# PSUM scratch and chained ordering for the per-block state up-sweep, with the stride-32 scan coefficients staged in the constants area and expanded into PSUM just before the scan

A Trainium2 kernel in Tile, reviewed for correctness before it was run.

## The reference

~~~python
import math
import jax, jax.numpy as jnp
from jax import lax
import numpy as np
D_MODEL = 1024
BATCH = 1
SEQ = 1024
DEPTH = 1
GRID_W = 64
CTX_LEN = 256
N_MIXERS = 2
S5_GROUP = 16
S5_GROUPS = D_MODEL // S5_GROUP
S5_STATE = 64
POOL_WINDOWS = (2, 4, 8, 16)
POOL_GROUPS = len(POOL_WINDOWS)
POOL_CH = D_MODEL // POOL_GROUPS
D_FF = 4 * D_MODEL
N_S5 = (DEPTH + N_MIXERS - 1) // N_MIXERS
N_POOL = DEPTH // N_MIXERS
DT_MIN = 1e-3
DT_MAX = 1e-1
EPS = 1e-6
kernel_name = "hybrid_s5_pool_prefix_dit"
def _rmsnorm(x, g):
    xf = x.astype(jnp.float32)
    y = xf * lax.rsqrt(jnp.mean(xf * xf, axis=-1, keepdims=True) + EPS)
    return (y * g.astype(jnp.float32)).astype(x.dtype)
def _modulate(h, shift, scale):
    return h * (1 + scale) + shift
def _mlp(h, w1, b1, w2, b2):
    a = jax.nn.relu(h @ w1 + b1)
    return (a * a) @ w2 + b2
def _s5_discretize(a_re, a_im, log_dt, b_re, b_im):
    f = jnp.float32
    a_re, a_im, b_re, b_im = a_re.astype(f), a_im.astype(f), b_re.astype(f), b_im.astype(f)
    dt = jnp.exp(log_dt.astype(f))[:, None]
    da_re, da_im = a_re * dt, a_im * dt
    mag = jnp.exp(da_re)
    lb_re, lb_im = mag * jnp.cos(da_im), mag * jnp.sin(da_im)
    den = a_re * a_re + a_im * a_im
    num_re, num_im = lb_re - 1.0, lb_im
    k_re = (num_re * a_re + num_im * a_im) / den
    k_im = (num_im * a_re - num_re * a_im) / den
    bb_re = k_re[..., None] * b_re - k_im[..., None] * b_im
    bb_im = k_re[..., None] * b_im + k_im[..., None] * b_re
    return lb_re, lb_im, da_re, da_im, bb_re, bb_im
def _apply_b(ug, bb_re, bb_im):
    return (jnp.einsum('blgh,gph->blgp', ug, bb_re),
            jnp.einsum('blgh,gph->blgp', ug, bb_im))
def _diag_scan(bu_re, bu_im, da_re, da_im, reverse):
    def combine(a, b):
        n1, r1, i1 = a
        n2, r2, i2 = b
        mag = jnp.exp(n2 * da_re)
        ang = n2 * da_im
        p_re, p_im = mag * jnp.cos(ang), mag * jnp.sin(ang)
        return (n1 + n2, p_re * r1 - p_im * i1 + r2, p_re * i1 + p_im * r1 + i2)
    n = jnp.ones((1, bu_re.shape[1], 1, 1), jnp.float32)
    _, h_re, h_im = lax.associative_scan(combine, (n, bu_re, bu_im), reverse=reverse, axis=1)
    return h_re, h_im
def _readout(h_re, h_im, c_re, c_im):
    f = jnp.float32
    return (jnp.einsum('blgp,ghp->blgh', h_re, c_re.astype(f))
            - jnp.einsum('blgp,ghp->blgh', h_im, c_im.astype(f)))
def _s5_mixer(u, uc, a_re, a_im, log_dt, b_re, b_im, c_re, c_im, d_skip, glu_w, glu_b, ctx_out):
    f = jnp.float32
    bsz, n_lat, _ = u.shape
    n_ctx = uc.shape[1]
    ug = u.astype(f).reshape(bsz, n_lat, S5_GROUPS, S5_GROUP)
    ucg = uc.astype(f).reshape(bsz, n_ctx, S5_GROUPS, S5_GROUP)
    y = jnp.zeros_like(ug)
    yc = jnp.zeros_like(ucg) if ctx_out else None
    for d in range(2):
        rev = d == 1
        lb_re, lb_im, da_re, da_im, bb_re, bb_im = _s5_discretize(
            a_re[d], a_im[d], log_dt[d], b_re[d], b_im[d])
        cu_re, cu_im = _apply_b(ucg, bb_re, bb_im)
        hc_re, hc_im = _diag_scan(cu_re, cu_im, da_re, da_im, rev)
        end = 0 if rev else -1
        h0_re, h0_im = hc_re[:, end], hc_im[:, end]
        if ctx_out:
            yc = yc + _readout(hc_re, hc_im, c_re[d], c_im[d])
        lu_re, lu_im = _apply_b(ug, bb_re, bb_im)
        start = -1 if rev else 0
        lu_re = lu_re.at[:, start].add(lb_re * h0_re - lb_im * h0_im)
        lu_im = lu_im.at[:, start].add(lb_re * h0_im + lb_im * h0_re)
        h_re, h_im = _diag_scan(lu_re, lu_im, da_re, da_im, rev)
        y = y + _readout(h_re, h_im, c_re[d], c_im[d])
    def post(yy, uu):
        out = yy.reshape(uu.shape) + d_skip.astype(f) * uu.astype(f)
        z = jax.nn.gelu(out).astype(uu.dtype)
        return z * jax.nn.sigmoid(z @ glu_w + glu_b)
    return post(y, u), (post(yc, uc) if ctx_out else None)
def _window_bounds(n, w):
    t = jnp.arange(n)
    return jnp.maximum(t - w // 2, 0), jnp.minimum(t + w - w // 2, n)
def _pool_grid(xg, w, rows):
    b, n, ch = xg.shape
    g = xg.reshape(b, rows, GRID_W, ch)
    s = jnp.cumsum(jnp.cumsum(g, axis=1), axis=2)
    s = jnp.pad(s, ((0, 0), (1, 0), (1, 0), (0, 0)))
    r_lo, r_hi = _window_bounds(rows, w)
    c_lo, c_hi = _window_bounds(GRID_W, w)
    s_hi = jnp.take(s, r_hi, axis=1)
    s_lo = jnp.take(s, r_lo, axis=1)
    tot = (jnp.take(s_hi, c_hi, axis=2) - jnp.take(s_hi, c_lo, axis=2)
           - jnp.take(s_lo, c_hi, axis=2) + jnp.take(s_lo, c_lo, axis=2))
    cnt = ((r_hi - r_lo)[:, None] * (c_hi - c_lo)[None, :]).astype(jnp.float32)
    return (tot / cnt[None, :, :, None] - g).reshape(b, n, ch)
def _pool_seq(xs, w):
    n = xs.shape[1]
    s = jnp.pad(jnp.cumsum(xs, axis=1), ((0, 0), (1, 0), (0, 0)))
    lo, hi = _window_bounds(n, w)
    cnt = (hi - lo).astype(jnp.float32)[None, :, None]
    return (jnp.take(s, hi, axis=1) - jnp.take(s, lo, axis=1)) / cnt - xs
def _pool_mixer(u, pool_w, pool_scale, rows):
    uf = u.astype(jnp.float32)
    parts = []
    for gi, w in enumerate(POOL_WINDOWS):
        xg = uf[..., gi * POOL_CH:(gi + 1) * POOL_CH]
        parts.append(_pool_grid(xg, w, rows) if rows is not None else _pool_seq(xg, w))
    p = jnp.stack(parts, axis=2).astype(u.dtype)
    y = jnp.einsum('blgc,gcd->blgd', p, pool_w).reshape(u.shape)
    return y * pool_scale
def setup_inputs(seed: int = 0) -> dict:
    key = jax.random.key(seed)
    ks = jax.random.split(key, 32)
    f = jnp.float32
    G, P, H, D = S5_GROUPS, S5_STATE, S5_GROUP, D_MODEL
    def nrm(k, shape, s):
        return jax.random.normal(k, shape, f) * s
    n_idx = jnp.arange(P, dtype=f)
    return {
        "x": nrm(ks[0], (BATCH, SEQ, D), 1.0),
        "c": nrm(ks[1], (BATCH, D), 1.0),
        "ctx": nrm(ks[2], (BATCH, CTX_LEN, D), 1.0),
        "c_ctx": nrm(ks[3], (D,), 1.0),
        "ada_w": nrm(ks[4], (DEPTH, D, 6 * D), 0.5 * D ** -0.5),
        "ada_b": nrm(ks[5], (DEPTH, 6 * D), 0.02),
        "norm1_g": 1.0 + nrm(ks[6], (DEPTH, D), 0.05),
        "norm2_g": 1.0 + nrm(ks[7], (DEPTH, D), 0.05),
        "s5_a_re": -0.5 + nrm(ks[8], (N_S5, 2, G, P), 0.02),
        "s5_a_im": math.pi * n_idx + nrm(ks[9], (N_S5, 2, G, P), 0.02),
        "s5_log_dt": jax.random.uniform(ks[10], (N_S5, 2, G), f,
                                         math.log(DT_MIN), math.log(DT_MAX)),
        "s5_b_re": nrm(ks[11], (N_S5, 2, G, P, H), H ** -0.5),
        "s5_b_im": nrm(ks[12], (N_S5, 2, G, P, H), H ** -0.5),
        "s5_c_re": nrm(ks[13], (N_S5, 2, G, H, P), P ** -0.5),
        "s5_c_im": nrm(ks[14], (N_S5, 2, G, H, P), P ** -0.5),
        "s5_d": nrm(ks[15], (N_S5, D), 1.0),
        "s5_glu_w": nrm(ks[16], (N_S5, D, D), D ** -0.5),
        "s5_glu_b": nrm(ks[17], (N_S5, D), 0.02),
        "pool_w": nrm(ks[18], (N_POOL, POOL_GROUPS, POOL_CH, POOL_CH), POOL_CH ** -0.5),
        "pool_scale": 1.0 + nrm(ks[19], (N_POOL, D), 0.05),
        "mlp_w1": nrm(ks[20], (DEPTH, D, D_FF), D ** -0.5),
        "mlp_b1": nrm(ks[21], (DEPTH, D_FF), 0.02),
        "mlp_w2": nrm(ks[22], (DEPTH, D_FF, D), D_FF ** -0.5),
        "mlp_b2": nrm(ks[23], (DEPTH, D), 0.02),
        "final_g": 1.0 + nrm(ks[24], (D,), 0.05),
    }
def reference(x, c, ctx, c_ctx, ada_w, ada_b, norm1_g, norm2_g,
              s5_a_re, s5_a_im, s5_log_dt, s5_b_re, s5_b_im, s5_c_re, s5_c_im,
              s5_d, s5_glu_w, s5_glu_b, pool_w, pool_scale,
              mlp_w1, mlp_b1, mlp_w2, mlp_b2, final_g):
    n_tok = x.shape[1]
    rows = n_tok // GRID_W
    last_ctx_reader = ((DEPTH - 1) // N_MIXERS) * N_MIXERS
    silu_c = jax.nn.silu(c)
    silu_cc = jax.nn.silu(c_ctx)
    h_ctx = ctx
    for i in range(DEPTH):
        ctx_in = i <= last_ctx_reader
        ctx_out = i < last_ctx_reader
        j = i // N_MIXERS
        mod = silu_c @ ada_w[i] + ada_b[i]
        sh1, sc1, g1, sh2, sc2, g2 = jnp.split(mod[:, None, :], 6, axis=-1)
        xn = _modulate(_rmsnorm(x, norm1_g[i]), sh1, sc1)
        if ctx_in:
            mod_c = silu_cc @ ada_w[i] + ada_b[i]
            csh1, csc1, cg1, csh2, csc2, cg2 = jnp.split(mod_c, 6)
            cn = _modulate(_rmsnorm(h_ctx, norm1_g[i]), csh1, csc1)
        if i % N_MIXERS == 0:
            y, yc = _s5_mixer(xn, cn, s5_a_re[j], s5_a_im[j], s5_log_dt[j],
                              s5_b_re[j], s5_b_im[j], s5_c_re[j], s5_c_im[j],
                              s5_d[j], s5_glu_w[j], s5_glu_b[j], ctx_out)
        else:
            y = _pool_mixer(xn, pool_w[j], pool_scale[j], rows)
            yc = _pool_mixer(cn, pool_w[j], pool_scale[j], None) if ctx_out else None
        x = x + g1 * y
        x = x + g2 * _mlp(_modulate(_rmsnorm(x, norm2_g[i]), sh2, sc2),
                          mlp_w1[i], mlp_b1[i], mlp_w2[i], mlp_b2[i])
        if ctx_out:
            h_ctx = h_ctx + cg1 * yc
            h_ctx = h_ctx + cg2 * _mlp(_modulate(_rmsnorm(h_ctx, norm2_g[i]), csh2, csc2),
                                       mlp_w1[i], mlp_b1[i], mlp_w2[i], mlp_b2[i])
    return _rmsnorm(x, final_g)
_drawn_inputs = setup_inputs
def setup_inputs(seed=0):
    import zlib
    import numpy as np
    out = dict(_drawn_inputs(seed))
    spreads = {}
    factors = {'ctx': 8.0,
     'c_ctx': 8.0,
     'norm1_g': 8.0,
     's5_a_re': 8.0,
     's5_log_dt': 2.743,
     's5_b_re': 3.328,
     's5_b_im': 3.302,
     's5_c_re': 3.281,
     's5_c_im': 3.147,
     's5_glu_b': 8.0,
     'mlp_b1': 6.183,
     'mlp_b2': 8.0}
    for name, (base, spread) in spreads.items():
        noise = np.random.default_rng([zlib.crc32(name.encode()), seed]).standard_normal(out[name].shape)
        drawn = base * np.exp(spread * noise) if base else spread * noise
        out[name] = __import__('jax').numpy.asarray(drawn.astype(out[name].dtype))
    for name, factor in factors.items():
        out[name] = (out[name] * factor).astype(out[name].dtype)
    return out
~~~

## The kernel before

This version passed the check below.

Parts that the change does not touch are left out, as marked.

~~~python
from contextlib import ExitStack
import concourse.bass as bass
import concourse.tile as tile
from concourse import mybir
from concourse._compat import with_exitstack
F32 = mybir.dt.float32
F32R = mybir.dt.float32r
AF = mybir.ActivationFunctionType
OP = mybir.AluOpType
D = 1024
NT = 1024
NC = 256
G = 64
EPS = 1e-6
PI = 3.141592653589793
TWO_PI_1 = 6.28125
TWO_PI_2 = 0.0019350051879882812
TWO_PI_3 = 3.0199159819567796e-07
MAGIC = 12582912.0
NPOW = 11
_W = [("id", 128), ("one", 1), ("hpi", 1), ("cc", 16), ("adab", 48), ("n1g", 8), ("n2g", 8),
      ("fg", 8), ("glub", 8), ("b1", 32), ("b2", 8), ("dg", 64), ("ex", NPOW),
      ("sel", 128), ("are", 64), ("aim", 64), ("ldt", 64)]
CO = {}
_o = 0
# ... lines 26 to 28 left out
NCST = _o
R3 = 776
NR3 = 11776
AHEAD = 2
M8AT = 35
PRE = 27
KSTEP = (1, 6, 12, 20, 31)
POOL_FILL = 2
DVE_E = ((0, 0), (0, 1), (1, 0), (1, 1), (2, 0))
@with_exitstack
def kernel_body(ctx, tc, cst, bc, x, xl, ada_w, glu_w, w1, w2, out):
    nc = tc.nc
    V, S, P, PE, SP = nc.vector, nc.scalar, nc.gpsimd, nc.tensor, nc.sync
    sp = ctx.enter_context(tc.tile_pool(name="sb", bufs=1))
    pp = ctx.enter_context(tc.tile_pool(name="ps", bufs=1, space=bass.MemoryType.PSUM))
    dp = ctx.enter_context(tc.tile_pool(name="dr", bufs=1, space=bass.MemoryType.DRAM))
    ctx.enter_context(tc.manual_schedule())
    T = sp.tile([128, R3 + NR3], F32, name="T")
    UT = sp.tile([128, 2560], F32, name="UT")
    GX = sp.tile([128, 1024], F32, name="GX", tag="gw")
    X0 = sp.tile([128, 3584], F32, name="X0", tag="r0")
    X1 = sp.tile([128, 16896], F32, name="X1", tag="r1")
    E2 = [sp.tile([128, 2048], F32, name=f"E2_{j}", tag=f"r2_{j}") for j in range(8)]
    PS = pp.tile([128, 4096], F32, name="PS")
    DX = dp.tile([8, 128 * 1280], F32, name="DX")
    DY = dp.tile([8, 128 * 1024], F32, name="DY")
    KD = dp.tile([8, 128 * 1024], F32, name="KD")
    def vw(ap, *dims):
        if len(dims) == 1:
            return ap
        names = "abcdef"[:len(dims)]
        return ap.rearrange("p (%s) -> p %s" % (" ".join(names), " ".join(names)),
                            **{names[i]: dims[i] for i in range(len(dims))})
    def size(dims):
        n = 1
        for d in dims:
            n *= d
        return n
    def at(tile_, off, *dims):
        return vw(tile_[:, off:off + size(dims)], *dims)
    def sb(off, *dims):
        assert R3 + off + size(dims) <= R3 + NR3
        return at(T, R3 + off, *dims)
    def bank(i, n=512, o=0):
        return PS[:, 512 * i + o:512 * i + o + n]
    def split(hi, lo, src, eng=V):
        S.copy(hi, src)
        eng.tensor_tensor(lo, src, hi.bitcast(F32), op=OP.subtract)
    def C(name, *dims):
        o, k = CO[name]
        return at(T, o, *(dims or (k,)))
    wo = [NCST]
    def small(*dims):
        o = wo[0]
        wo[0] += size(dims)
        assert wo[0] <= R3, wo[0]
        return at(T, o, *dims)
    ident, one, hpi, adab = C("id"), C("one"), C("hpi"), C("adab")
    BR, BI, S1, S2, S3 = 0, 1024, 2048, 3072, 4096
    PG, PT = 5120, 6656
    ETM = 8192
    SG = 10752
    XU = 6656
# ... lines 92 to 102 left out
    selg = sb(SG, 8, 16, 8)
    P.tensor_copy(selg, vw(ident, 8, 16)[:, :, :, None].to_broadcast([128, 8, 16, 8]))
    sc = small(8, 2)
    ang, dre, kk, tb = (at(E2[i], 0, 64, NPOW) for i in range(4))
    pwr, pwi = at(E2[2], 704, 64, NPOW), at(UT, 576, 64, NPOW)
    KT = 0
    dt, dre1, dim1 = (at(UT, KT + 64 * i, 64) for i in range(3))
    exb = C("ex")[:, None, :].to_broadcast([128, 64, NPOW])
    ssq = bank(1, 160)
    sqt = [at(E2[5], 0, 1280), at(E2[6], 0, 1280), at(E2[7], 0, 1280), at(X0, 2048, 1280)]
# ... lines 113 to 115 left out
    def sum_squares(j):
        a = vw(sqt[sqb[j]], 8, 160)
        for g in range(8):
            PE.matmul(ssq, C("sel"), a[:, g], start=(j, g) == (0, 0), stop=(j, g) == (7, 7))
    S.activation(dt, C("ldt"), AF.Exp)
    S.activation(sc, C("cc", 8, 2), AF.Exp, scale=-1.0)
    V.tensor_tensor(dim1, C("aim"), dt, op=OP.mult)
    V.tensor_tensor(dre1, C("are"), dt, op=OP.mult)
    V.tensor_tensor(ang, dim1[:, :, None].to_broadcast([128, 64, NPOW]), exb, op=OP.mult)
    V.tensor_tensor(dre, dre1[:, :, None].to_broadcast([128, 64, NPOW]), exb, op=OP.mult)
    S.activation(dre, dre, AF.Exp)
    V.tensor_scalar(kk, ang, 1.0 / (2 * PI), MAGIC, op0=OP.mult, op1=OP.add)
    V.tensor_scalar(kk, kk, MAGIC, None, op0=OP.subtract)
    for c in (TWO_PI_1, TWO_PI_2, TWO_PI_3):
        V.scalar_tensor_tensor(ang, kk, -c, ang, op0=OP.mult, op1=OP.add)
# ... lines 131 to 134 left out
    for j in (0, 2):
# ... lines 136 to 138 left out
        sum_squares(j)
    V.tensor_scalar(sc, sc, 1.0, None, op0=OP.add)
    V.reciprocal(sc, sc)
    V.tensor_tensor(sc, sc, C("cc", 8, 2), op=OP.mult)
    are, aim = C("are"), C("aim")
    q = [at(UT, KT + 192 + 64 * i, 64) for i in range(6)]
    V.tensor_tensor(q[1], are, are, op=OP.mult)
    V.tensor_tensor(q[2], aim, aim, op=OP.mult)
    V.tensor_tensor(q[1], q[1], q[2], op=OP.add)
    V.reciprocal(q[1], q[1])
    V.tensor_tensor(pwi, dre, tb, op=OP.mult)
    V.tensor_tensor(pwr, dre, kk, op=OP.mult)
    pt = [sb(PT + 512 * i, 64, 8) for i in range(3)]
    pg = [sb(PG + 512 * i, 64, 8) for i in range(3)]
    fw, bw = slice(0, 64), slice(64, 128)
    for i, pw in ((0, pwr), (1, pwi)):
        S.copy(pt[i][fw], pw[fw, :, 8:0:-1])
        S.copy(pt[i][bw], pw[bw, :, 1:9])
    for j in range(4, 8):
        squares(j)
        sum_squares(j)
    V.tensor_scalar(q[0], pwr[:, :, 1], 1.0, None, op0=OP.subtract)
    V.tensor_tensor(q[3], pwi[:, :, 1], aim, op=OP.mult)
    V.tensor_tensor(q[2], q[0], are, op=OP.mult)
    V.tensor_tensor(q[4], pwi[:, :, 1], are, op=OP.mult)
    V.tensor_tensor(q[2], q[2], q[3], op=OP.add)
    V.tensor_tensor(q[3], q[0], aim, op=OP.mult)
    V.tensor_tensor(q[2], q[2], q[1], op=OP.mult)
    V.tensor_tensor(q[4], q[4], q[3], op=OP.subtract)
    V.tensor_tensor(q[3], q[4], q[1], op=OP.mult)
    for i, pw in ((0, pwr), (1, pwi)):
        S.copy(pg[i][fw], pw[fw, :, 0:8])
        S.copy(pg[i][bw], pw[bw, :, 7::-1])
    br, bi, bd_, bs = (sb(o, 64, 16) for o in (BR, BI, S1, S2))
    def b_bar(a, b):
        gs = slice(a, b)
        n = b - a
        kre, kim = (q[i][:, gs, None].to_broadcast([128, n, 16]) for i in (2, 3))
        t1, t2 = (at(E2[4], 704 * i, n, 16) for i in range(2))
        V.tensor_tensor(t1, br[:, gs], kre, op=OP.mult)
        V.tensor_tensor(t2, bi[:, gs], kim, op=OP.mult)
        V.tensor_tensor(bd_[:, gs], bi[:, gs], kre, op=OP.mult)
        V.tensor_tensor(bi[:, gs], br[:, gs], kim, op=OP.mult)
        V.tensor_tensor(br[:, gs], t1, t2, op=OP.subtract)
        V.tensor_tensor(bi[:, gs], bi[:, gs], bd_[:, gs], op=OP.add)
        V.tensor_tensor(bs[:, gs], br[:, gs], bi[:, gs], op=OP.add)
        V.tensor_tensor(bd_[:, gs], bi[:, gs], br[:, gs], op=OP.subtract)
    b_bar(20, 64)
    V.tensor_tensor(pt[2], pt[0], pt[1], op=OP.add)
    b_bar(0, 20)
    LR = [PS[:, o:o + 64] for o in (2048, 2240)]
    LI = [vw(PS[:, o + 64:o + 192], 64, 2) for o in (2048, 2240)]
    L32 = vw(PS[:, 2560:2816], 2, 32, 2, 2)
    LP = {}
    def pool_transitions():
        o = CO["ldt"][0]
        for n, j, c in ((0, POOL_FILL, at(T, o, 24)), (1, POOL_FILL, at(T, o + 24, 24)), (1, 0, small(24))):
            gs = slice(8 * j, 8 * j + 8)
            lr, li = c[:, 0:8], vw(c[:, 8:24], 8, 2)
            P.tensor_copy(lr, pwr[:, gs, 8 + n])
            P.tensor_scalar(li[:, :, 0], pwi[:, gs, 8 + n], -1.0, None, op0=OP.mult)
            P.tensor_copy(li[:, :, 1], pwi[:, gs, 8 + n])
            LP[n, j] = lr, li
    def transitions():
        for n in range(2):
            li = pwi[:, :, 8 + n]
            V.tensor_copy(LR[n], pwr[:, :, 8 + n])
            V.tensor_scalar(LI[n][:, :, 0], li, -1.0, None, op0=OP.mult)
            V.tensor_copy(LI[n][:, :, 1], li)
        l32 = L32.rearrange("p a g k c -> p (a g) k c")
        V.tensor_copy(l32[:, :, 0], pwr[:, :, 10:11].to_broadcast([128, 64, 2]))
        V.tensor_copy(l32[:, :, 1, 0], pwi[:, :, 10])
        V.tensor_scalar(l32[:, :, 1, 1], pwi[:, :, 10], -1.0, None, op0=OP.mult)
        V.tensor_tensor(pg[2], pg[0], pg[1], op=OP.add)
    nev = [0]
    def e_products(j, hlf):
        eng, tm = (V, at(UT, 0, 5, 512)) if (j, hlf) in DVE_E else (P, sb(ETM, 5, 512))
        er, ei, t = (vw(tm[:, i], 4, 16, 8) for i in (2 * hlf, 2 * hlf + 1, 4))
        gs = slice(8 * j + 4 * hlf, 8 * j + 4 * hlf + 4)
        sh = [128, 4, 16, 8]
        pr, pi, ps_ = (v[:, gs, None].to_broadcast(sh) for v in pt)
        b, d, s = (v[:, gs, :, None].to_broadcast(sh) for v in (br, bd_, bs))
        eng.tensor_tensor(ei, ps_, b, op=OP.mult)
        eng.tensor_tensor(t, pi, s, op=OP.mult)
        eng.tensor_tensor(er, ei, t, op=OP.subtract)
        eng.tensor_tensor(t, pr, d, op=OP.mult)
        eng.tensor_tensor(ei, ei, t, op=OP.add)
        return er, ei
    def e_turn(j, hlf, er, ei):
        for pr_ in range(2):
            b = bank(2 + nev[0] % 2)
            nev[0] += 1
            for gg in range(2):
                g = 2 * pr_ + gg
                for c, e in ((0, er), (1, ei)):
                    PE.transpose(b[:, 128 * (2 * gg + c):128 * (2 * gg + c) + 128],
                                 e[:, g].rearrange("p h t -> p (h t)"), ident)
            S.copy(at(E2[j], 256 * (4 * hlf + 2 * pr_), 512), b)
    def cond1(k):
        for s in range(4):
            PE.matmul(bank(0)[32 * s:32 * s + 2], sc[:, k, :], aw[k][:, 512 * s:512 * s + 512], start=k == 0, stop=k == 7)
    row = at(E2[7], 0, 2048)
    pool_e = {}
    def pool_products(j, hlf):
        pool_e[j, hlf] = e_products(j, hlf)
    R = bank(5, 160, 256)
    v_, r_, t_ = (at(GX, 160 * i, 160) for i in range(3))
# ... lines 246 to 253 left out
    def scale_x(j):
        xv = xu(j, 8, 160)
        V.tensor_tensor(xv, xv, R[:, None].to_broadcast([128, 8, 160]), op=OP.mult)
    tp = {}
    def dve_products(j, hlf):
        tp[j, hlf] = e_products(j, hlf)
    def turn_e(j, hlf):
        e_turn(j, hlf, *(tp if (j, hlf) in DVE_E else pool_e)[j, hlf])
    pool_transitions()
    transitions()
# ... lines 264 to 297 left out
    BD, KS = PT, PT + 768
# ... lines 299 to 304 left out
    def aw2(n):
        if n in C2X:
            return at(GX, 0, 1024)
        if n >= C2C and n % 3 == C2C % 3:
            return at(X0, 2048, 1024)
        return sb(AW2[n % 2 if n < C2C else (n - C2C) % 3 - 1], 1024)
    def load_aw2(n, eng=SP):
        if n < 32:
            part, k = 2 + n // 8, n % 8
            eng.dma_start(out=aw2(n), in_=ada_w[128 * k:128 * k + 128, 1024 * part:1024 * part + 1024])
    def cond2_next():
# ... lines 316 to 320 left out
        for s in range(4):
            PE.matmul(bank(7)[32 * s:32 * s + 1, 0:256], sc[:, k, 0:1], aw2(n)[:, 256 * s:256 * s + 256], start=k == 0, stop=k == 7)
        late.extend([n + 2] if n + 2 <= C2C else [n + 2, n + 3] if n + 2 == C2C + 1 else [n + 3])
        if k < 7:
            return
# ... lines 326 to 329 left out
    def cond2_turn():
        part, rw = turns.pop(0)
        for j in range(8):
            PE.transpose(bank(0)[:, 8 * part + j:8 * part + j + 1], rw[:, 128 * j:128 * j + 128], ident[0:1, 0:1])
    def cond2_mods():
        for part in range(2, 6):
            m = small(8)
            V.tensor_tensor(m, bank(0, 8, 8 * part), adab[:, 8 * part:8 * part + 8], op=OP.add)
            mods.append(m)
    mb = vw(bank(7, 32), 16, 2)
    for j in range(16):
        PE.transpose(mb[:, j], row[0:2, 128 * j:128 * j + 128], ident[0:2, 0:2])
    md = small(16, 2)
    sh1, a1 = md[:, 0:8], md[:, 8:16]
    scale_x(2)
    turn_e(1, 1)
    V.tensor_tensor(md, mb, adab[:, 0:16, None].to_broadcast([128, 16, 2]), op=OP.add)
    V.scalar_tensor_tensor(a1, a1, 1.0, C("n1g")[:, :, None].to_broadcast([128, 8, 2]), op0=OP.add, op1=OP.mult)
    mup = vw(bank(6, 256), 8, 32)
    for g in range(8):
        PE.matmul(mup[:, g], selg[:, g].rearrange("p h t -> p (h t)"), md.rearrange("p a b -> p (a b)"), start=True, stop=True)
    mu = at(T, CO["sel"][0], 8, 2, 8, 2)
    load_aw2(0)
    load_aw2(1)
    S.copy(mu, vw(bank(6, 256), 8, 2, 8, 2))
    turn_e(5, 0)
    pool_products(6, 0)
    scale_x(3)
    dve_products(2, 0)
    def mod_lat(j, g):
        xv = xu(j)[:, g, :, 16:80]
        S.activation(xv, xv, AF.Identity, scale=mu[:, g, 1, j, 0:1], bias=mu[:, g, 0, j, 0:1])
    def mod_ctx(j):
        xv = xu(j)[:, :, :, 0:16]
        sc_, sh_ = (mu[:, :, i, j, 1:2][:, :, :, None].to_broadcast([128, 8, 2, 16]) for i in (1, 0))
        return [lambda: V.tensor_tensor(xv, xv, sc_, op=OP.mult), lambda: V.tensor_tensor(xv, xv, sh_, op=OP.add)]
    def save_u(j):
        SP.dma_start(out=DX[j].rearrange("(p c) -> p c", p=128), in_=xu(j, 1280))
    CT = at(X0, 0, 64, 2, 2, 14)
    LT = at(X1, 0, 64, 2, 2, 66)
    sbk = (0, 1, 6)
    def step(out_, src, n, gs, ta, tb_, eng=V):
        sh = list(out_.shape)
        lr, li = (LR[n][:, gs], LI[n][:, gs]) if eng is V else LP[n, gs.start // 8]
        lr, li = lr[:, :, None, None].to_broadcast(sh), li[:, :, :, None].to_broadcast(sh)
        ops = [lambda: eng.tensor_tensor(ta, src, lr, op=OP.mult),
               lambda: eng.tensor_tensor(tb_, src[:, :, ::-1], li, op=OP.mult),
               lambda: eng.tensor_tensor(out_, out_, ta, op=OP.add),
               lambda: eng.tensor_tensor(out_, out_, tb_, op=OP.add)]
        return ops if eng is V else [ops[i] for i in (0, 2, 1, 3)]
    def woven(*streams):
        streams = [list(q) for q in streams]
        n = max(map(len, streams))
        for i in range(n):
            for q in streams:
                if i < len(q):
                    q[i]()
    ns = [0]
    def states(j, g):
        e, uj = at(E2[j], 0, 8, 2, 128), xu(j)
        b = bank(sbk[ns[0] % 3], 320).rearrange("p (c f s) -> p c f s", c=2, f=2)
        ns[0] += 1
        for c in range(2):
            PE.matmul(b[0:64, c], e[:, g, c, 0:64], uj[:, g], start=True, stop=True)
            PE.matmul(b[64:128, c, :, 16:80], e[:, g, c, 64:128], uj[:, g, ::-1, 16:80][:, :, ::-1], start=True, stop=True)
            PE.matmul(b[64:128, c, :, 0:16], e[:, g, c, 64:128], uj[:, g, ::-1, 0:16][:, :, ::-1], start=True, stop=True)
        S.copy(LT[:, 8 * j + g], b[:, :, ::-1, 14:80])
        S.copy(CT[:, 8 * j + g], b[:, :, ::-1, 0:14])
    def ups(j, a, b):
        n, gs = b - a, slice(8 * j + a, 8 * j + b)
        la, lb = LT[:, gs, :, 1], LT[:, gs, :, 0]
        t = (at(UT, 0, n, 2, 66), at(UT, 1056, n, 2, 66))
        return step(lb, la, 0, gs, *t) + step(lb[:, :, :, 1::2], lb[:, :, :, 0::2], 1, gs, *(v[:, :, :, 0:33] for v in t))
    def ups_ctx(j):
        gs = slice(8 * j, 8 * j + 8)
        ca, cb = CT[:, gs, :, 1], CT[:, gs, :, 0]
        u = (at(UT, 2112, 8, 2, 14), at(UT, 2336, 8, 2, 14))
        return step(cb, ca, 0, gs, *u) + step(cb[:, :, :, 1::2], cb[:, :, :, 0::2], 1, gs, *(v[:, :, :, 0:7] for v in u))
    cr, cd, cs = (sb(o, 64, 16) for o in (S3, S1, S2))
    def gt(j):
        return at(E2[j], 0, 8, 2, 128)
    def start_readout_tables():
        P.tensor_tensor(sb(S2, 1024), sb(S3, 1024), sb(ETM, 1024), op=OP.add)
        P.tensor_tensor(sb(S1, 1024), sb(S3, 1024), sb(ETM, 1024), op=OP.subtract)
        make_g(0)
        P.memset(sb(BD, 768), 0.0)
        make_g(1)
    def make_g(j):
        for hlf in range(2):
            gs = slice(8 * j + 4 * hlf, 8 * j + 4 * hlf + 4)
            gl = slice(4 * hlf, 4 * hlf + 4)
            sh = [128, 4, 16, 8]
            pr, pi, ps_ = (v[:, gs, None].to_broadcast(sh) for v in pg)
            c, d, s = (v[:, gs, :, None].to_broadcast(sh) for v in (cr, cd, cs))
            k1, t = (at(GX, 512 * i, 4, 16, 8) for i in range(2))
            o = [gt(j)[:, gl, i] for i in range(2)]
            k1f, tf = (at(GX, 512 * i, 4, 128) for i in range(2))
            P.tensor_tensor(k1, ps_, c, op=OP.mult)
            P.tensor_tensor(t, pi, s, op=OP.mult)
            P.tensor_tensor(o[0], k1f, tf, op=OP.subtract)
            P.tensor_tensor(t, pr, d, op=OP.mult)
            P.tensor_tensor(o[1], tf, k1f, op=OP.subtract)
    def ksr(j, o, *dims):
        r = 32 + 64 * (j % 2)
        return sb(KS + o, *dims)[r:r + 16]
    def k_blocks(j):
        bd = sb(BD, 8, 2, 48)
        gs = slice(8 * j, 8 * j + 8)
        for c, b_ in ((0, br), (1, bi)):
            S.copy(bd[0:64, :, c, 32:48], b_[0:64, gs])
            S.copy(bd[64:128, :, c, 0:16], b_[64:128, gs])
# ... lines 441 to 446 left out
    def k_evac(j, hlf):
        bv = bank((2, 3)[hlf]).rearrange("p (g h t) -> p g t h", g=4, t=8)
        gh = slice(4 * hlf, 4 * hlf + 4)
        S.copy(ksr(j, 0, 8, 15, 16)[:, gh, 0:8], bv[0:16])
        S.copy(ksr(j, 0, 8, 15, 16)[:, gh, 8:15], bv[32:48, :, 1:8])
        S.copy(ksr(j, 1920, 8, 16)[:, gh], bv[32:48, :, 0])
    def k_finish(j, eng=V):
        k0, kf, dj = ksr(j, 0, 8, 15, 16)[:, :, 7], ksr(j, 1920, 8, 16), ksr(j, 2048, 8, 16)
        eng.tensor_tensor(dj, ident[32:48, None, 32:48].to_broadcast([16, 8, 16]),
                        C("dg")[32:48, 8 * j:8 * j + 8, None].to_broadcast([16, 8, 16]), op=OP.mult)
        eng.tensor_tensor(kf, kf, dj, op=OP.add)
        eng.tensor_tensor(k0, k0, kf, op=OP.add)
# ... lines 459 to 461 left out
    for g in range(8):
        mod_lat(0, g)
    woven(mod_ctx(0))
    save_u(0)
    turn_e(2, 0)
    for j in range(4, 8):
        scale_x(j)
    woven(mod_ctx(1))
    turn = {(0, 2): ((4, 1),), (0, 6): ((6, 0),), (1, 3): ((5, 1),), (1, 7): ((7, 0),), (2, 5): ((6, 1),), (3, 3): ((7, 1),)}
    more = {(4, 1): (5, 1), (6, 0): (7, 0), (5, 1): (6, 1), (6, 1): (7, 1)}
    turned = False
    KAT = (5, 6, 7)
    hooks = {}
    for i, j in enumerate(KAT):
        for g, fs in ((0, [(k_blocks, i)]), (2, [(k_mm, i, 0)]), (3, [(k_evac, i, 0)]), (5, [(k_mm, i, 1)]), (6, [(k_evac, i, 1)])):
            hooks[j, g] = [lambda f=f: f[0](*f[1:]) for f in fs]
    C2AT = [(j, g) for j in range(8) for g in ((3, 7) if j < 3 else (7,) if j == 3 else (1, 4, 6))]
    for j in range(8):
        for g in range(8):
            states(j, g)
            for g_ in [g] if j < 6 else range(2 * g, 2 * g + 2) if j == 6 and g < 4 else []:
                mod_lat(j + 1, g_)
            if j + 1 < 8 and g == (7 if j < 6 else 3):
                save_u(j + 1)
            for f_ in hooks.get((j, g), ()):
                f_()
            while late and (late[0] != 6 or turned):
                load_aw2(late.pop(0), S)
            for e_ in turn.get((j, g), ()):
                turn_e(*e_)
                if e_ in more:
                    pool_products(*more[e_])
                if e_ == (7, 0):
                    SP.dma_start(out=sb(ETM, 1024), in_=bc[:, 3072:4096])
                if e_ == (7, 1):
                    turned = True
                    start_readout_tables()
            if (j, g) in C2AT:
                cond2_next()
        mc = mod_ctx(j + 2) if j + 2 < 8 else []
        if j == 0:
            woven(ups(j, 0, 4), mc)
            woven(ups(j, 4, 8), ups_ctx(j))
        else:
            woven(mc + ups_ctx(j), ups(j, 0, 8))
        if j in KAT:
            k_finish(KAT.index(j))
        if 2 < j < 7:
            make_g(j - 1)
    make_g(6)
    make_g(7)
    m3 = at(UT, 0, 2, 32, 2)
    m12 = [vw(bank(i, 128), 32, 2, 2) for i in (1, 6)]
    def slot(i):
        return CT[:, :, :, 0, i] if i < 14 else LT[:, :, :, 0, i - 14]
    M8, HC, YT, UO = 0, 2048, 6656, (10496, 9216)
    YE, G0R = 2048, 3072
    def load_u(j):
        SP.dma_start(out=sb(UO[j % 2], 1280), in_=DX[j].rearrange("(p c) -> p c", p=128))
    def load_m8(j):
        SP.dma_start(out=at(X0, 1024 * (j % 2), 1024), in_=KD[j].rearrange("(p c) -> p c", p=128))
    def turn_m8(j):
        src = at(X0, 1024 * (j % 2), 8, 8, 16)
        dst = sb(M8 + 1024 * (j % 2), 8, 16, 8)
        if j <= POOL_FILL:
            S.copy(dst, src.rearrange("p g t h -> p g h t"))
        else:
            P.tensor_copy(dst, src.rearrange("p g t h -> p g h t"))
    def load_g0(k):
        SP.dma_start(out=at(X0, G0R, 2, 256), in_=glu_w.rearrange("(k p) n -> p k n", p=128)[:, k:k + 2, 0:256])
    def fill_fours(j, a=0, b=8, q0=0, q1=32, eng=None):
        eng = eng or (P if j == POOL_FILL else V)
        gs, n = slice(8 * j + a, 8 * j + b), q1 - q0
        x_ = LT[:, gs, :, 0]
        t = [at(GX, 0, b - a, 2, n)] * 2 if eng is P else [at(UT, 512 * i, b - a, 2, n) for i in range(2)]
        return step(x_[:, :, :, 2 * q0 + 2:2 * q1 + 1:2], x_[:, :, :, 2 * q0 + 1:2 * q1:2], 1, gs, *t, eng)
    for q in range(1, 40):
        if q - 8 in KSTEP[:-1]:
            k_finish(3 + KSTEP.index(q - 8))
        if q in KSTEP:
            j = 3 + KSTEP.index(q)
            k_blocks(j)
            for hlf in range(2):
                k_mm(j, hlf)
                k_evac(j, hlf)
        if q % 3 == 0:
            cond2_next()
        while late:
            load_aw2(late.pop())
        if turns and q % 3 == 2:
            cond2_turn()
        if q == M8AT:
            turn_m8(0)
            turn_m8(1)
        if q == PRE + 7:
            woven(fill_fours(0, q1=PRE, eng=P))
        if q == 12:
            for i in range(2):
                load_m8(i)
            load_g0(0)
        for hf in range(2):
            p = slot(2 * q - 1)[:, 32 * hf:32 * hf + 32]
            V.tensor_tensor(m12[hf], p[:, :, None].to_broadcast([128, 32, 2, 2]), L32[:, hf], op=OP.mult)
        for hf in range(2):
            V.tensor_tensor(m3[:, hf], m12[hf][:, :, 1, ::-1], slot(2 * q + 1)[:, 32 * hf:32 * hf + 32], op=OP.add)
        for hf in range(2):
            V.tensor_tensor(slot(2 * q + 1)[:, 32 * hf:32 * hf + 32], m12[hf][:, :, 0], m3[:, hf], op=OP.add)
    while turns:
        cond2_turn()
    assert nc2[0] == 32
    zs = []
    warm = small(1)
    def zt(j):
        return vw(zs[j][:, :], 2, 1024)
    def hc_t(j):
        return sb(HC + 2048 * (j % 2), 8, 2, 2, 64)
    def lat(j, f, a=0, b=8):
        return LT[:, 8 * j + a:8 * j + b, :, 1 - f, 2 - f:66 - f]
    def hc_copy(j, f, a=0, b=8):
        hc, s_ = hc_t(j)[:, a:b], lat(j, f, a, b)
        S.copy(hc[0:64, :, :, 1 - f], s_[0:64])
        S.copy(hc[64:128, :, :, f], s_[64:128, :, :, ::-1])
    def fill_pairs(j, a=0, b=8):
        gs = slice(8 * j + a, 8 * j + b)
        t = [at(UT, 1024 * i, b - a, 2, 64) for i in range(2)] if j != POOL_FILL else [at(GX, 0, 8, 2, 64)] * 2
        return step(lat(j, 0, a, b), lat(j, 1, a, b), 0, gs, *t, V if j != POOL_FILL else P)
    def ybank(j, hlf):
        return bank((7, 5, 6)[(2 * j + hlf) % 3])
# ... lines 590 to 596 left out
    def readout(j, hlf):
# ... lines 598 to 608 left out
        ye = at(X0, YE + 512 * hlf, 4, 128)
        S.copy(ye, vw(b, 4, 128))
        SP.dma_start(out=DY[j].rearrange("(g p c) -> p g c", g=8, p=128)[:, 4 * hlf:4 * hlf + 4], in_=ye)
    def load_y(j):
        SP.dma_start(out=sb(YT + 1024 * (j % 2), 1024), in_=DY[j].rearrange("(p c) -> p c", p=128))
    def act(j):
        yt = sb(YT + 1024 * (j % 2), 1024)
        S.activation(yt, yt, AF.Gelu_apprx_tanh)
        zs.append(sp.tile([128, 2048], F32R, name=f"z_{j}", tag=f"r2_{j}"))
        z = zt(j)
        S.copy(z[:, 0], yt)
        (V if j > 4 else P).tensor_tensor(z[:, 1], yt, z[:, 0].bitcast(F32), op=OP.subtract)
    def mm3(o, wt, xt, start, stop):
        PE.matmul(o, wt[0], xt[0], start=start, stop=False)
        PE.matmul(o, wt[0], xt[1], start=False, stop=False)
        PE.matmul(o, wt[1], xt[0], start=False, stop=stop)
    halves = [slice(0, 512), slice(512, 1024)]
    def gate01_w(k):
        raw = at(X0, G0R, 2, 256)[:, k % 2]
# ... lines 628 to 632 left out
    def gate01(k):
        w, z = at(GW0, 512 * (k % 2), 2, 256), zt(k)
        for a, b in ((0, 0), (1, 0), (0, 1)):
            for d in range(2):
                for hf, hs_ in enumerate(halves):
                    PE.matmul(bank(2 * d + hf), w[:, a, 128 * d:128 * d + 128], z[:, b, hs_],
                              start=k == 0 and not a + b, stop=k == 7 and b == 1)
# ... lines 640 to 643 left out
    load_m8(3)
    woven(fill_fours(POOL_FILL))
    woven(fill_pairs(POOL_FILL))
    GW0 = sp.tile([128, 1024], F32R, name="GW0", tag="gw")
    for i in range(AHEAD):
        readout_u(i // 2, i % 2)
    woven(fill_fours(0, q0=PRE))
    for a in (0, 4):
        hc_copy(0, 1, a, a + 4)
        woven(fill_pairs(0, a, a + 4))
        hc_copy(0, 0, a, a + 4)
    cond2_mods()
    g1, sh2, a2, g2 = mods
    g2b2 = small(8)
    V.scalar_tensor_tensor(a2, a2, 1.0, C("n2g"), op0=OP.add, op1=OP.mult)
    V.tensor_tensor(g2b2, g2, C("b2"), op=OP.mult)
    def raw_gw(k):
        return at(UT, 768 * (k % 5), 768) if k % 5 < 3 else at(X0, 768 * (k % 5 - 3), 768)
    def load_gw(k):
        SP.dma_start(out=raw_gw(k), in_=glu_w[128 * k:128 * k + 128, 256:1024])
# ... lines 664 to 666 left out
    for j in range(9):
        if j + 1 < 8:
            if j == 0:
                woven(fill_fours(1, 0, 4))
                hc_copy(1, 1, 0, 4)
                turn_m8(2)
                woven(fill_pairs(1, 0, 4))
            elif j + 1 != POOL_FILL:
                woven(fill_fours(j + 1))
                hc_copy(j + 1, 1)
                woven(fill_pairs(j + 1))
        if j == 7:
            W = sp.tile([128, 16896], F32R, name="W", tag="r1")
# ... lines 680 to 689 left out
        if j == 0:
            S.activation(warm, one, AF.Gelu_apprx_tanh)
        elif j + 1 == POOL_FILL:
            for f in (1, 0):
                hc_copy(j + 1, f, 0, 4)
        elif j + 1 < 8:
            hc_copy(j + 1, 0)
        if j < 8:
            readout(j, 1)
            load_y(j)
        if j == 0:
            hc_copy(1, 0, 0, 4)
            woven(fill_fours(1, 4, 8))
            hc_copy(1, 1, 4, 8)
            woven(fill_pairs(1, 4, 8))
            hc_copy(1, 0, 4, 8)
        if j + 1 == POOL_FILL:
# ... lines 707 to 710 left out
        if j:
            for i in (4, 5) if j == 1 else (j + 4,):
                if i < 8:
                    load_m8(i)
# ... lines 715 to 725 left out
    A = sp.tile([128, 3584], F32R, name="A", tag="r0")
    acc = sb(0, 8, 1024)
    ss = at(UT, 2048, 512)
    ring = [[sb(10240 + 512 * i, 512) for i in range(3)] + [at(UT, 512 * i, 512) for i in range(4)]]
    nt = [0]
    def tmp():
        nt[0] += 1
        return ring[0][nt[0] % len(ring[0])]
    for d in range(8):
        S.dma_start(out=acc[:, d], in_=xl[128 * d:128 * d + 128])
    def gate(b, d, hf, k):
        w, z, ds_ = gw[k], zt(k), slice(128 * d - 256, 128 * d - 128)
        mm3(b, (w[:, 0, ds_], w[:, 1, ds_]), (z[:, 0, halves[hf]], z[:, 1, halves[hf]]), k == 0, k == 7)
    raw = sb(8192, 2048), at(UT, 0, 2048)
    def wpart(i):
        return at(W, 4096 * i, 4096)
    def raw1(b):
        return vw(raw[b > 1], 8, 256)
    def load_w1(b):
        SP.dma_start(out=raw1(b), in_=w1.rearrange("(k p) f -> p k f", p=128)[:, :, 256 * b:256 * b + 256])
    def load_w2(b):
        SP.dma_start(out=vw(raw[0], 2, 1024), in_=w2.rearrange("(k p) f -> p k f", p=128)[:, 2 * b:2 * b + 2])
    def w1s(b):
        return vw(wpart((3, 1)[b % 2]), 2, 8, 256)
    def w2s(b):
        return vw(wpart((0, 2)[b % 2]), 2, 2, 1024)
    def split_w1(b):
        split(w1s(b)[:, 0], w1s(b)[:, 1], raw1(b))
    def split_w2(b, eng=V):
        split(w2s(b)[:, 0], w2s(b)[:, 1], vw(raw[0], 2, 1024), eng)
    zf = {}
    def z_sum(d, hf):
# ... lines 758 to 766 left out
    def sq_sum(toks):
        n, o = toks.stop - toks.start, toks.start % 512
        return ss if n == 512 else sb(8192 + o, n)
    def sum_sq(d, toks, eng=None):
        n, ss = toks.stop - toks.start, sq_sum(toks)
        if d == 0:
            S.activation(ss, acc[:, d, toks], AF.Square)
        else:
            sq = tmp()[:, 0:n]
            S.activation(sq, acc[:, d, toks], AF.Square)
            (eng or P).tensor_tensor(ss, ss, sq, op=OP.add)
    def gate_outs(units, hf, sq=True):
        for i in range(len(units) + 1):
            if i == 0:
                z_sum(units[0][0], hf)
            if i + 1 < len(units):
                z_sum(units[i + 1][0], hf)
            if i < len(units):
                gate_out(bank(units[i][1]), units[i][0], hf)
            if i and sq:
# ... lines 787 to 805 left out
    def norm_rows(r, b, toks=halves[0]):
        n = toks.stop - toks.start
        for c in range(n // 128):
            PE.matmul(bank(b, 128, 128 * c), r[:, c:c + 1].to_broadcast([128, 128]), ident, start=True, stop=True)
        return bank(b, n)
    def norm2(ds, hf, rb, eng=V):
        hs_, xn = halves[hf], {}
        def first(d):
            xn[d] = tmp()
            V.tensor_tensor(xn[d], acc[:, d, hs_], rb, op=OP.mult)
            S.activation(xn[d], xn[d], AF.Identity, scale=a2[:, d:d + 1], bias=sh2[:, d:d + 1])
        for d in ds[:2]:
            first(d)
# ... lines 819 to 830 left out
    for k in range(8):
        if k in (3, 7):
            gate01(k if k == 7 else 6)
        for d in range(2, 6):
            gate(bank(2 + d), d, 0, k)
# ... lines 836 to 865 left out
    def m1_mm(b, f, hf, ks=range(8)):
        o = bank((2, 0, 1, 3)[na[0] % 4])
        w, fs = w1s(b), slice(128 * f, 128 * f + 128)
        for k in ks:
            z = zt(k)
# ... lines 871 to 874 left out
    def m1_out(b, f, o):
        r = tmp()
        a = at(A, 1024 * (na[0] % 4), 2, 512) if na[0] % 4 < 3 else at(GW0, 0, 2, 512)
        na[0] += 1
        S.activation(r, o, AF.Relu, bias=C("b1")[:, 2 * b + f:2 * b + f + 1])
# ... lines 880 to 882 left out
    def m2_(b, toks, ds, aa, o_=0):
        w = w2s(b)
        n = toks.stop - toks.start
        ts = slice(o_, o_ + n)
        for f in range(2):
            for d in ds:
                ds_ = slice(128 * d, 128 * d + 128)
                mm3(bank(4 + d % 4, n), (w[:, 0, f, ds_], w[:, 1, f, ds_]), (aa[f][:, 0, ts], aa[f][:, 1, ts]), f == 0, f == 1)
        for d in ds:
            o = acc[:, d, toks]
            V.scalar_tensor_tensor(o, bank(4 + d % 4, n), g2[:, d:d + 1], o, op0=OP.mult, op1=OP.add)
    def m2_sq(b, toks, ds, aa, o_=0, eng=None):
        for d in ds:
            m2_(b, toks, [d], aa, o_)
# ... lines 897 to 916 left out
    aa = {}
    for i, (b, hf) in enumerate(order[:-1]):
        if i == 1:
            oo = {}
            for n in range(16):
                if n == 3:
                    r_, *_ = norm_cols(7)
                elif n == 9:
                    rb = norm_rows(r_, 2)
                na[0] += n // 8
# ... lines 927 to 943 left out
            next_w2(1)
        else:
            aa[b, hf] = [m1_(b, f, hf) for f in range(2)]
        if b == 2:
# ... lines 948 to 952 left out
        if i == 2:
            next_w1(2)
        elif i == 3:
            next_w2(2)
        elif b > 1 and hf == 0 and b < 15:
            next_w1(b + 1)
            next_w2(b + 1)
    first, toks = halves[0], (slice(512, 768), slice(768, 1024))
    m2_sq(15, first, range(5), aa[15, 0], eng=V)
    ab = [m1_(15, 0, 1)]
# ... lines 963 to 981 left out
    for d in range(8):
        m2_sq(15, toks[1], [d], ab, 256)
        last(d, first, rb)
        if d == 2:
            r_ = next(n1)
        elif d > 2:
            next(n1, 0)
    rb = norm_rows(r_, 3, toks[0])
# ... lines 990 to 1007 left out
def _layout(i):
# ... lines 1009 to 1020 left out
    ex = np.tile(np.array(list(range(9)) + [16, 32], f), (128, 1))
    tok = np.arange(128) % 8
    sel = (tok[:, None] == tok[None]).astype(f)
    dg = np.tile(np.asarray(i["s5_d"])[0].reshape(G, 16).T, (8, 1))
# ... lines 1025 to 1035 left out
_INS = ["cst", "bc", "x", "xl", "ada_w", "glu_w", "w1", "w2"]
def kernel(**inputs):
# ... lines 1038 to 1045 left out
    for name in _INS:
        a = _np.ascontiguousarray(laid[name])
        arrays[f"in_{name}_dram"] = a
        args.append(nc.dram_tensor(f"in_{name}_dram", a.shape, _mybir.dt.from_np(a.dtype), kind="ExternalInput").ap())
    args.append(nc.dram_tensor("out_0_dram", (D, NT), _mybir.dt.float32, kind="ExternalOutput").ap())
# ... lines 1051 to 1056 left out
~~~

## The change

The up-sweep over each block's latent and context states is rewritten as five pieces whose products go to two PSUM scratch regions, TA and TB, instead of UT. The pieces are chained so that the next piece's first product issues between the current piece's two adds. To free PSUM, `states` rotates over two banks instead of three. The expanded L32 table is no longer built early: its real and imaginary parts wait in constant columns that the discretisation has finished with, and `scan_transitions` expands them right before the scan.

~~~diff
--- before.py
+++ after.py
@@ -188,8 +188,10 @@
     b_bar(0, 20)
     LR = [PS[:, o:o + 64] for o in (2048, 2240)]
     LI = [vw(PS[:, o + 64:o + 192], 64, 2) for o in (2048, 2240)]
     L32 = vw(PS[:, 2560:2816], 2, 32, 2, 2)
+    TA, TB = 2432, 2960
+    L32R, L32I = C("are"), C("aim")
     LP = {}
     def pool_transitions():
         o = CO["ldt"][0]
         for n, j, c in ((0, POOL_FILL, at(T, o, 24)), (1, POOL_FILL, at(T, o + 24, 24)), (1, 0, small(24))):
@@ -204,13 +206,16 @@
             li = pwi[:, :, 8 + n]
             V.tensor_copy(LR[n], pwr[:, :, 8 + n])
             V.tensor_scalar(LI[n][:, :, 0], li, -1.0, None, op0=OP.mult)
             V.tensor_copy(LI[n][:, :, 1], li)
+        V.tensor_copy(L32R, pwr[:, :, 10])
+        V.tensor_copy(L32I, pwi[:, :, 10])
+        V.tensor_tensor(pg[2], pg[0], pg[1], op=OP.add)
+    def scan_transitions():
         l32 = L32.rearrange("p a g k c -> p (a g) k c")
-        V.tensor_copy(l32[:, :, 0], pwr[:, :, 10:11].to_broadcast([128, 64, 2]))
-        V.tensor_copy(l32[:, :, 1, 0], pwi[:, :, 10])
-        V.tensor_scalar(l32[:, :, 1, 1], pwi[:, :, 10], -1.0, None, op0=OP.mult)
-        V.tensor_tensor(pg[2], pg[0], pg[1], op=OP.add)
+        V.tensor_copy(l32[:, :, 0], L32R[:, :, None].to_broadcast([128, 64, 2]))
+        V.tensor_copy(l32[:, :, 1, 0], L32I)
+        V.tensor_scalar(l32[:, :, 1, 1], L32I, -1.0, None, op0=OP.mult)
     nev = [0]
     def e_products(j, hlf):
         eng, tm = (V, at(UT, 0, 5, 512)) if (j, hlf) in DVE_E else (P, sb(ETM, 5, 512))
         er, ei, t = (vw(tm[:, i], 4, 16, 8) for i in (2 * hlf, 2 * hlf + 1, 4))
@@ -366,9 +371,9 @@
     def save_u(j):
         SP.dma_start(out=DX[j].rearrange("(p c) -> p c", p=128), in_=xu(j, 1280))
     CT = at(X0, 0, 64, 2, 2, 14)
     LT = at(X1, 0, 64, 2, 2, 66)
-    sbk = (0, 1, 6)
+    sbk = (0, 1)
     def step(out_, src, n, gs, ta, tb_, eng=V):
         sh = list(out_.shape)
         lr, li = (LR[n][:, gs], LI[n][:, gs]) if eng is V else LP[n, gs.start // 8]
         lr, li = lr[:, :, None, None].to_broadcast(sh), li[:, :, :, None].to_broadcast(sh)
@@ -386,26 +391,37 @@
                     q[i]()
     ns = [0]
     def states(j, g):
         e, uj = at(E2[j], 0, 8, 2, 128), xu(j)
-        b = bank(sbk[ns[0] % 3], 320).rearrange("p (c f s) -> p c f s", c=2, f=2)
+        b = bank(sbk[ns[0] % 2], 320).rearrange("p (c f s) -> p c f s", c=2, f=2)
         ns[0] += 1
         for c in range(2):
             PE.matmul(b[0:64, c], e[:, g, c, 0:64], uj[:, g], start=True, stop=True)
             PE.matmul(b[64:128, c, :, 16:80], e[:, g, c, 64:128], uj[:, g, ::-1, 16:80][:, :, ::-1], start=True, stop=True)
             PE.matmul(b[64:128, c, :, 0:16], e[:, g, c, 64:128], uj[:, g, ::-1, 0:16][:, :, ::-1], start=True, stop=True)
         S.copy(LT[:, 8 * j + g], b[:, :, ::-1, 14:80])
         S.copy(CT[:, 8 * j + g], b[:, :, ::-1, 0:14])
-    def ups(j, a, b):
-        n, gs = b - a, slice(8 * j + a, 8 * j + b)
-        la, lb = LT[:, gs, :, 1], LT[:, gs, :, 0]
-        t = (at(UT, 0, n, 2, 66), at(UT, 1056, n, 2, 66))
-        return step(lb, la, 0, gs, *t) + step(lb[:, :, :, 1::2], lb[:, :, :, 0::2], 1, gs, *(v[:, :, :, 0:33] for v in t))
-    def ups_ctx(j):
+    def ups(j):
+        def piece(out_, src, n, a, b):
+            sh = list(out_.shape)[1:]
+            return step(out_, src, n, slice(8 * j + a, 8 * j + b), *(vw(PS[:, o:o + size(sh)], *sh) for o in (TA, TB)))
         gs = slice(8 * j, 8 * j + 8)
-        ca, cb = CT[:, gs, :, 1], CT[:, gs, :, 0]
-        u = (at(UT, 2112, 8, 2, 14), at(UT, 2336, 8, 2, 14))
-        return step(cb, ca, 0, gs, *u) + step(cb[:, :, :, 1::2], cb[:, :, :, 0::2], 1, gs, *(v[:, :, :, 0:7] for v in u))
+        la, lb, ca, cb = LT[:, gs, :, 1], LT[:, gs, :, 0], CT[:, gs, :, 1], CT[:, gs, :, 0]
+        return [piece(lb[:, 0:4], la[:, 0:4], 0, 0, 4), piece(lb[:, 4:8], la[:, 4:8], 0, 4, 8), piece(cb, ca, 0, 0, 8),
+                piece(lb[:, :, :, 1::2], lb[:, :, :, 0::2], 1, 0, 8), piece(cb[:, :, :, 1::2], cb[:, :, :, 0::2], 1, 0, 8)]
+    def chained(pieces, between=()):
+        between = list(between)
+        pieces[0][0]()
+        for i, (_, m2, a1, a2) in enumerate(pieces):
+            m2()
+            a1()
+            if i + 1 < len(pieces):
+                pieces[i + 1][0]()
+            elif between:
+                between.pop(0)()
+            a2()
+        for f in between:
+            f()
     cr, cd, cs = (sb(o, 64, 16) for o in (S3, S1, S2))
     def gt(j):
         return at(E2[j], 0, 8, 2, 128)
     def start_readout_tables():
@@ -498,13 +514,9 @@
                     start_readout_tables()
             if (j, g) in C2AT:
                 cond2_next()
         mc = mod_ctx(j + 2) if j + 2 < 8 else []
-        if j == 0:
-            woven(ups(j, 0, 4), mc)
-            woven(ups(j, 4, 8), ups_ctx(j))
-        else:
-            woven(mc + ups_ctx(j), ups(j, 0, 8))
+        chained(ups(j), mc)
         if j in KAT:
             k_finish(KAT.index(j))
         if 2 < j < 7:
             make_g(j - 1)
@@ -534,8 +546,9 @@
         gs, n = slice(8 * j + a, 8 * j + b), q1 - q0
         x_ = LT[:, gs, :, 0]
         t = [at(GX, 0, b - a, 2, n)] * 2 if eng is P else [at(UT, 512 * i, b - a, 2, n) for i in range(2)]
         return step(x_[:, :, :, 2 * q0 + 2:2 * q1 + 1:2], x_[:, :, :, 2 * q0 + 1:2 * q1:2], 1, gs, *t, eng)
+    scan_transitions()
     for q in range(1, 40):
         if q - 8 in KSTEP[:-1]:
             k_finish(3 + KSTEP.index(q - 8))
         if q in KSTEP:
~~~

## The check

The check is the build for the chip, then a run in the instruction-level simulator with its race detector on. The run must end, and the outputs must be finite and agree with the reference within bounds. The ways it can end:

A. it passes
B. a data race: two accesses to the same memory (SBUF, PSUM or DRAM) that nothing orders, a PSUM bank conflict among them
C. a semaphore race: a wait that different increments can meet, or an increment or clear that is not ordered with a wait and can change what the wait sees
D. deadlock or hang: instructions wait on each other for ever, whether the build finds the cycle, the simulator stops, or the run times out
E. NaN or inf turns up in an output or on the way
F. wrong values: finite, but they differ from the reference by more than the check allows
G. a read of memory that was never written or still holds another tile's data, or an access out of bounds
H. the build refuses the kernel: no space, an operand or instruction that the hardware rules do not allow, or a check of the builder such as low-precision accumulation
I. the chip stops the program with an error

## The review, before the run

**PSUM scratch regions.** The largest pieces are [4, 2, 66] and [8, 2, 33], both 528 columns.
- TA is 2432..2959 and TB is 2960..3487, so they touch banks 4, 5 and 6.
- LI[1] ends at 2304 + 128 = 2432, so LR and LI survive.
- TA covers L32 (2560..2815), which is why its expansion moved.
- TA and TB cover R (2816..2975). R's last readers are the `scale_x(j)` calls for j = 4..7, issued on Vector before the main loop. Safe.
- Bank 6 is dropped from `sbk`. `mup` is drained by `S.copy(mu, ...)` before the loop, and m12 comes after it. In the visible loop code PE uses banks 0, 1, 2, 3 and 7. No conflict found.

**PSUM operand rules.** `ta = src * lr` has one PSUM input, and so do `tb_ = src * li` and `out_ + ta`. All elements are fp32. The Trainium skill's "Advanced Engine Details and Errata" allows one instruction to read several PSUM banks, so crossing from bank 4 to bank 5 is not a concern in itself.

**`chained` order.** Each trip runs m2, a1, the next m1, then a2.
- The next m1 overwrites TA after a1 has read it. The next m2 overwrites TB after a2.
- Piece 3 reads `lb`, finished by pieces 0 and 1. Piece 4 reads `cb`; piece 2's a2 is issued before piece 3's m2, well ahead of it.
- Both `mod_ctx` lambdas run, in order.

**Two-bank `states`.** PE waits on the copies out of the same bank. This costs time only.

**Staging L32R and L32I: the place that deserves the least trust.** `L32R, L32I = C("are"), C("aim")` are written in `transitions()` and read in `scan_transitions()`, after the whole main loop. The question is who else owns those columns in between.
- `_W` lists `("sel", 128), ... ("are", 64), ("aim", 64), ("ldt", 64)` consecutively. With s = CO["sel"][0], `are` is s+128..s+191 and `aim` is s+192..s+255 (the packing loop is hidden, but nothing else is plausible).
- `mu = at(T, CO["sel"][0], 8, 2, 8, 2)` spans 8·2·8·2 = 256 columns, s..s+255. It therefore covers all of `are` and `aim` as well as `sel`.
- `S.copy(mu, vw(bank(6, 256), 8, 2, 8, 2))` comes after `transitions()` and before the scan. It replaces every L32R and L32I value.

The order is well synchronised and the bytes are initialised, so no race or unwritten read is reported. Before the change, L32 went straight from pwr and pwi into PSUM, so nothing needed `are` or `aim` by then. The pool coefficients escape because they sit in `ldt` and in a `small(24)` of their own.

**Effect in numbers.** L32R becomes mu for g = 4, 5, and L32I becomes mu for g = 6, 7. Each 32-column block of mu is 16 shift entries followed by 16 scale entries `a1 = (1 + sc) * n1g`, alternating latent and context. State groups 16..31 and 48..63 therefore get a1 for both the real and the imaginary part.
- norm1_g is about 8, so the latent multiplier has modulus about 8·√2 ≈ 11.
- c_ctx is scaled by 8, so silu has rms near 5.7 and the context `sc` has deviation near 2.8. Context a1 values reach tens, and moduli of 30 or more are common.
- The scan `for q in range(1, 40)` applies the multiplier 39 times in sequence. 11^39 is about 1e40 and 30^39 is about 1e57, against an fp32 limit of 3.4e38. Tiny dt makes the initial states small, perhaps 1e-8, but the context columns still overflow by many orders.

The states become inf. The complex add then forms inf − inf = NaN, and the readout matmuls, GLU and MLP spread it over the channels. The correct multiplier has modulus at most about 1, so finite but wrong output is the less likely symptom.

**Chances.** A 4%, B 3%, C 1%, D 1%, E 73%, F 15%, G 1%, H 2%, I 0%.

Forecast: E

## The result

The version produced NaN or inf.

~~~text
NonfiniteError: PS_78 has 9 nonfinite elements, 0.10986328125%
~~~

## The repair

A later version passed the same check. Against the failing version:

~~~diff
--- before.py
+++ after.py
@@ -184,19 +184,19 @@
         V.tensor_tensor(bs[:, gs], br[:, gs], bi[:, gs], op=OP.add)
         V.tensor_tensor(bd_[:, gs], bi[:, gs], br[:, gs], op=OP.subtract)
     b_bar(20, 64)
     V.tensor_tensor(pt[2], pt[0], pt[1], op=OP.add)
     b_bar(0, 20)
     LR = [PS[:, o:o + 64] for o in (2048, 2240)]
     LI = [vw(PS[:, o + 64:o + 192], 64, 2) for o in (2048, 2240)]
     L32 = vw(PS[:, 2560:2816], 2, 32, 2, 2)
     TA, TB = 2432, 2960
-    L32R, L32I = C("are"), C("aim")
+    L32R, L32I = PS[:, 3840:3904], PS[:, 3904:3968]
     LP = {}
     def pool_transitions():
         o = CO["ldt"][0]
         for n, j, c in ((0, POOL_FILL, at(T, o, 24)), (1, POOL_FILL, at(T, o + 24, 24)), (1, 0, small(24))):
             gs = slice(8 * j, 8 * j + 8)
             lr, li = c[:, 0:8], vw(c[:, 8:24], 8, 2)
             P.tensor_copy(lr, pwr[:, gs, 8 + n])
             P.tensor_scalar(li[:, :, 0], pwi[:, gs, 8 + n], -1.0, None, op0=OP.mult)
             P.tensor_copy(li[:, :, 1], pwi[:, gs, 8 + n])
~~~

## Why

**The fault.** The change stages the stride-32 coefficients in two 64-column constant fields with `L32R, L32I = C("are"), C("aim")`. `transitions()` fills them early, and `scan_transitions()` reads them after the whole `for j in range(8)` block loop. Another owner takes those columns in between.

`mu = at(T, CO["sel"][0], 8, 2, 8, 2)` spans 256 columns of T. The field `("sel", 128)` holds only 128. `_W` places `("are", 64)` and `("aim", 64)` directly after it, so with fields packed in that order mu covers `sel`, `are` and `aim` exactly.

**Order of events.**
1. `V.tensor_copy(L32R, pwr[:, :, 10])` and its partner for `L32I` run inside `transitions()`.
2. `S.copy(mu, vw(bank(6, 256), 8, 2, 8, 2))` overwrites both.
3. The block loop uses mu properly as shift and scale.
4. `scan_transitions()` expands what is now part of mu into L32.
5. `for q in range(1, 40)` multiplies by it.

All these accesses are ordered and all bytes are written, so neither the race detector nor the check for unwritten memory has anything to report.

**Arithmetic.** L32R receives the mu columns of g = 4 and 5, and L32I those of g = 6 and 7. Each g holds 16 shifts and then 16 scales. State groups 16..31 and 48..63 therefore get `(1 + scale) * n1g` for both the real and the imaginary part. With norm1_g near 8 the latent ones have modulus near 11, and the context ones reach further because c_ctx is scaled by 8. The recurrence applies the multiplier 39 times, slot 1 through slot 79. 11^39 is about 1e40, against an fp32 limit of 3.4e38. Small initial states delay the overflow, but the larger context multipliers pass the limit by a wide margin.

**The message.** 9 elements at 0.10986328125% means a view of 8192 elements in PS. The operand `m12[hf][:, :, 1, ::-1]` of the m3 add has 128·32·2 = 8192 elements. The count fits a few products overflowing in the scan's PSUM scratch, caught before any of them reaches a state slot. The message names no instruction, and other 8192-element views of PS exist. One is `bv[0:16]` in `k_evac`, but it does not depend on L32.

**The repair.** Its only line is `L32R, L32I = PS[:, 3840:3904], PS[:, 3904:3968]`. These are columns 256..383 of bank 7. In the printed code before the scan, bank 7 is written only in columns 0..31 (`mb`) and 0..255 (`cond2_next`); `ybank` takes the bank after the scan. A matmul with `start` in that bank clears status bits and not data, as the Trainium skill's "PSUM — Partial Sum Buffer" page states, so the staged values stay. This cures the fault: the scan gets its true multipliers again.

The rest of the change, namely TA and TB, `chained` and the two-bank `states`, is unchanged by the repair and passed with it, so it had no part in the failure.

**Not settled.** The packing loop for `CO` is left out above, as are the trip of q at which overflow first appeared and the elements it hit. The magnitudes are estimates.

## On a chip

The fault would harm the chip too: the copy into mu replaces the coefficients in SBUF in plain program order, and the scan would then grow until it gave inf, NaN or badly wrong states. This rests on the code; nothing shown suggests the chip would raise an error for it.

## The review in hindsight

The review named the cause and the letter. What decided it was asking who else owns the staged columns between their write and their late read. It then compared the extent of mu, 8·2·8·2 = 256 columns, with the 128 that `sel` declares: "It therefore covers all of `are` and `aim` as well as `sel`."

The step from wrong values to E also held. It worked out what the bytes become, saw a multiplier of modulus above 8, and raised it to the 39 sequential steps of the scan instead of stopping at "wrong coefficients".

One detail goes further than the run shows. The review carries the overflow on to inf − inf and into the channels, while the tool reported 9 elements of PS and nothing later. Its figure of 1e-8 for the initial states is given without a derivation. The scaled `s5_log_dt` puts dt between about 6e-9 and 2e-3, so the figure is near the low end, and larger states would overflow sooner.

## What to carry to other kernels

When a change moves a read later, or parks values in a buffer whose first use is finished, list every write to those bytes up to the new read. Include views built from an offset with `at(...)`, and compute each view's full extent instead of trusting the field name it starts from. An ordered overwrite of initialised memory inside one tile is neither a race nor an unwritten read, so here it showed up only in the values. In a recurrence, raise the wrong coefficient to the trip count before choosing between wrong values and overflow.
